# A change to a kernel

A Trainium2 kernel in Tile. Each change is traced through the code before it is run; then its result is given, and at the end why.

## The inputs

From the reference program:

~~~python
D_MODEL = 2048
BATCH = 1
SEQ = 512
DEPTH = 2
CHUNK = 64
N_META = 16
D_A = D_MODEL // 2
CONV_WIDTH = 31
H_B = 8
DH_B = D_MODEL // (2 * H_B)
D_C = D_MODEL // 8
H_IDX = 16
D_IDX = 64
TOPK_MAX = 256
Q_BLOCK = 128
N_BUCKETS = 32
MAX_DISTANCE = 128
D_MIX_EVEN = D_A + H_B * DH_B
EVEN_SPLITS = (D_A, D_A, D_A, H_B * DH_B, D_C, H_B * DH_B, H_IDX * D_IDX, D_IDX, H_IDX)
P_EVEN = sum(EVEN_SPLITS)
H_C = 16
DK_C = D_MODEL // H_C
DV_C = D_MODEL // H_C
D_REC = H_C * DK_C
N_EVEN = (DEPTH + 1) // 2
N_ODD = DEPTH // 2
RMS_EPS = 1e-6
LN_EPS = 1e-5
NEG_INF = -1e30
kernel_name = 'chunk_causal_hybrid_conv_dsa_hgrn2'
_drawn_inputs = setup_inputs
def setup_inputs(seed: int = 0) -> dict:
    key = jax.random.key(seed)
    ks = jax.random.split(key, 20)
    nrm = lambda k, shape, s: jax.random.normal(k, shape, jnp.float32) * s
    return {
        'x': nrm(ks[0], (BATCH, SEQ, D_MODEL), 1.0),
        'meta_tokens': nrm(ks[1], (N_META, D_MODEL), 1.0),
        'norm_gain': 1.0 + nrm(ks[2], (DEPTH, D_MODEL), 0.02),
        'final_norm_gain': 1.0 + nrm(ks[3], (D_MODEL,), 0.02),
        'rel_bias_table': nrm(ks[4], (N_BUCKETS, H_B), 0.5),
        'w_in_even': nrm(ks[5], (N_EVEN, D_MODEL, P_EVEN), D_MODEL ** -0.5),
        'conv_w': nrm(ks[6], (N_EVEN, CONV_WIDTH, D_A), CONV_WIDTH ** -0.5),
        'conv_b': nrm(ks[7], (N_EVEN, D_A), 0.01),
        'conv_ln_gain': 1.0 + nrm(ks[8], (N_EVEN, D_A), 0.02),
        'conv_ln_bias': nrm(ks[9], (N_EVEN, D_A), 0.01),
        'kv_norm_gain': 1.0 + nrm(ks[10], (N_EVEN, D_C), 0.02),
        'w_uk': nrm(ks[11], (N_EVEN, H_B, D_C, DH_B), D_C ** -0.5),
        'w_uv': nrm(ks[12], (N_EVEN, H_B, D_C, DH_B), D_C ** -0.5),
        'w_out_even': nrm(ks[13], (N_EVEN, D_MIX_EVEN, D_MODEL), D_MIX_EVEN ** -0.5),
        'w_in_odd': nrm(ks[14], (N_ODD, D_MODEL, 4 * D_REC), D_MODEL ** -0.5),
        'lb_logits': nrm(ks[15], (DEPTH, D_REC), 0.1),
        'rec_norm_gain': 1.0 + nrm(ks[16], (N_ODD, D_REC), 0.02),
        'w_out_odd': nrm(ks[17], (N_ODD, D_REC, D_MODEL), D_REC ** -0.5),
    }
def setup_inputs(seed=0):
    import zlib
    import numpy as np
    out = dict(_drawn_inputs(seed))
    spreads = {}
    factors = {'norm_gain': 2.893,
     'final_norm_gain': 8.64,
     'conv_b': 8.0,
     'conv_ln_gain': 31.73,
     'conv_ln_bias': 58.231,
     'kv_norm_gain': 8.0,
     'lb_logits': 8.0,
     'rec_norm_gain': 25.773}
    for name, (base, spread) in spreads.items():
        noise = np.random.default_rng([zlib.crc32(name.encode()), seed]).standard_normal(out[name].shape)
        drawn = base * np.exp(spread * noise) if base else spread * noise
        out[name] = __import__('jax').numpy.asarray(drawn.astype(out[name].dtype))
    for name, factor in factors.items():
        out[name] = (out[name] * factor).astype(out[name].dtype)
    return out
~~~

## The kernel

This version passes the check below. Parts that the changes do not touch are left out, as marked.

~~~python
import math
from contextlib import ExitStack
import numpy as np
import concourse.bass as bass
import concourse.bass_isa as bass_isa
import concourse.tile as tile
from concourse import mybir
from concourse._compat import with_exitstack
F32 = mybir.dt.float32
F32R = mybir.dt.float32r
F16 = mybir.dt.float16
U8 = mybir.dt.uint8
# ... lines 13 to 15 left out
OP = mybir.AluOpType
AX = mybir.AxisListType.X
SEQ = 512
NM = 16
T = SEQ + NM
HT = T // 2
D = 2048
KT = D // 128
HB = 8
NB = 4
TOPK = 128
CW = 31
# ... lines 28 to 33 left out
BOFF = 527
LEVELS = (1, 2, 4, 8, 16, 32, 64)
KS, QS = 2.0 ** 14, 1.0
EROLE = {"gt": "em", "gb": "em", "qh": "em", "rstd": "em", "u": "em",
         "z": "ec", "acc": "ec", "sq": "ec",
# ... lines 39 to 45 stand in the diff
V_CW = 48
V_CB = V_CW + 8 * CW
V_LG = V_CB + 8
V_LB = V_LG + 8
V_KV = V_LB + 8
# ... lines 51 to 54 left out
S_KW, S_QI, S_C, S_GLU, S_GQ, S_GA = 0, 3, 1, 11, 27, 43
# ... lines 56 to 58 left out
S_OO = S_G + 16
NS = S_OO + 16
@with_exitstack
def trunk_kernel(ctx: ExitStack, tc: tile.TileContext, x: bass.AP, w: bass.AP, wukv: bass.AP,
# ... lines 63 to 65 left out
    V, S, G, P, Q = nc.vector, nc.scalar, nc.gpsimd, nc.tensor, nc.sync
    def band(level):
        return tc.high_priority(level * 1000000)
    WGT, EVAC, SIDE, CONV = 5, 4, 3, 2
    consts = ctx.enter_context(tc.tile_pool(name="consts", bufs=1, side="left"))
    wpool = ctx.enter_context(tc.tile_pool(name="wpool", bufs=3, side="left"))
    main_ps = ctx.enter_context(tc.tile_pool(name="main_ps", bufs=3, space=bass.MemoryType.PSUM))
    side_ps = ctx.enter_context(tc.tile_pool(name="side_ps", bufs=3, space=bass.MemoryType.PSUM))
    dram = ctx.enter_context(tc.tile_pool(name="dram", bufs=1, space=bass.MemoryType.DRAM))
    def cst(shape, dt, name):
        return consts.tile(shape, dt, name=name, bufs=1)
    def ps1():
        return side_ps.tile([128, 512], F32, name="s1", bufs=4)
    def pso():
        return side_ps.tile([128, 512], F32, name="po", bufs=1)
# ... lines 81 to 84 left out
    Q.dma_start(vec, vecs)
    ident = cst([128, 128], F32, "ident")
    Q.dma_start(ident, ident_in)
# ... lines 88 to 95 left out
    ones_a = ones_of(1.0 / 1024, "ones_a")
    ones_h = cst([128, 128], F32R, "ones_h")
    S.activation(ones_h, ones_c, AF.Copy, scale=2.0)
# ... lines 99 to 102 left out
    eps_l = cst([128, 1], F32, "eps_l")
    V.memset(eps_l, LN_EPS)
    warm_in = wpool.tile([128, 1024], F16, name="wl", bufs=5)[:, :512]
    V.memset(warm_in, 1.0)
    warm = main_ps.tile([128, 512], F32, name="mps", bufs=3)
    for n in [512] * 10 + [264, 264, 512] * 6:
        P.matmul(warm[:, :n], warm_in[:, :128], warm_in[:, :n], start=True, stop=True)
# ... lines 110 to 117 left out
        V.tensor_scalar(u, total.bitcast(I32), 24, 23, op0=OP.logical_shift_right, op1=OP.logical_shift_left)
# ... lines 119 to 128 left out
    with band(WGT + 1):
        for i, (at, n) in enumerate(((V_G0, 16), (V_G1, 16), (V_LG, 8), (V_LB, 8), (V_KV, 2), (V_RG, 16))):
            V.tensor_reduce(vabs[:, i:i + 1], vec[:, at:at + n], axis=AX, op=OP.max, apply_absolute_value=True)
        V.memset(vabs[:, 6:], 0.0)
        all_sum(vmax, vabs, bass_isa.ReduceOp.absmax)
        V.tensor_tensor(vmax, vmax, vmax, op=OP.mult)
# ... lines 135 to 138 left out
        for i, at in enumerate((V_G0, V_G1)):
            V.tensor_scalar(gains[:, i, :], vec[:, at:at + 16], xscale[i][0], None, op0=OP.mult)
    stat = cst([128, 3, 16], F32, "stat")
    with band(WGT + 1):
        V.memset(stat, 0.0)
    with band(CONV):
        V.tensor_scalar(vec[:, V_CW:V_CB], vec[:, V_CW:V_CB], 0.5, None, op0=OP.mult)
    def load_raw(s, pieces=1):
        w32 = wpool.tile([128, 2048], F32, name="w32", bufs=3)
        n = 2048 // pieces
        for i in range(pieces):
            queued["Q"] = Q.dma_start(w32[:, i * n:(i + 1) * n], w[s, :, i * n:(i + 1) * n])
        return w32
    def square_sum(src, ss):
        junk = wpool.tile([128, 2048], BF16, name="junk", bufs=1)
        S.activation(junk[:, :src.shape[-1]], src, AF.Square, accum_out=ss)
# ... lines 155 to 160 left out
        V.tensor_scalar(inv, u, back, None, op0=OP.add)
        return sc.bitcast(F32), inv.bitcast(F32)
    def split_weights(src, sc):
        hi = wpool.tile([128, 1024], F16, name="wh", bufs=5)
        lo = wpool.tile([128, 1024], F16, name="wl", bufs=5)
        queued["S"] = S.activation(hi, src, AF.Identity, scale=sc)
        V.scalar_tensor_tensor(lo, src, sc, hi, op0=OP.mult, op1=OP.subtract)
        return hi, lo
    def behind(name):
        return tc.issue_after(queued[name].ins) if name in queued else ExitStack()
    def load(s, back, keep=None, known=None):
        w32 = load_raw(s)
        if known is None:
            ss = wpool.tile([128, 1], F32, name="ss", bufs=4)
            with behind("S"):
                square_sum(w32, ss)
            total = wpool.tile([128, 1], F32, name="tot", bufs=4) if keep is None else keep
            all_sum(total, ss)
            known = scales(total, back)
# ... lines 180 to 190 stand in the diff
        parts = [(p[:, :sl.stop - sl.start], sl) for p, sl in parts]
        with band(WGT):
            hi, lo, inv = load(s, back, keep, known)
        for n, half in enumerate(order):
            for o, sl in parts:
                for k in range(8):
                    kt = half * 8 + k
                    xh, xl = X[kt]
                    ws = slice(k * 128, k * 128 + 128)
                    if xh.shape[-1] == SEQ:
# ... lines 201 to 207 stand in the diff
        for w32, m, ring in todo:
            ring = [r or bank for r in ring]
            parts = [(r(), sl) for r, sl in zip(ring, columns(True))]
            jobs.append((w32, m, [(p[:, :sl.stop - sl.start], sl) for p, sl in parts]))
            with band(WGT):
# ... lines 213 to 216 left out
        for k in range(KT):
            for w32, m, parts in jobs:
                for o, sl in parts:
                    queued["P"] = P.matmul(o[:m], w32[:, k * 128:k * 128 + m], X[k][:, sl],
                                           start=k == 0, stop=k == KT - 1)
        return [parts for w32, m, parts in jobs]
    def put(dst, parts, inv):
        o = T - dst.shape[-1]
        for p, sl in parts:
            S.activation(dst[:, sl.start - o:sl.stop - o], p[:dst.shape[0]], AF.Identity, scale=inv)
    def evac(dst, parts, rstd):
        o = T - dst.shape[-1]
        for p, sl in parts:
            V.tensor_tensor(dst[:, sl.start - o:sl.stop - o], p[:dst.shape[0]], rstd[:dst.shape[0], sl],
                            op=OP.mult)
    def split_rounded(pool, src):
        xh = pool.tile([128, T], F32R, name="ch", bufs=2)
        xl = pool.tile([128, T], F32R, name="cl", bufs=2)
        S.activation(xh, src, AF.Identity)
        V.tensor_tensor(xl, src, xh.bitcast(F32), op=OP.subtract)
        return xh, xl
    def split(pair, src, scale):
        xh, xl = pair[:, 0, :], pair[:, 1, :]
        S.activation(xh, src, AF.Identity, scale=scale)
        V.scalar_tensor_tensor(xl, src, scale, xh, op0=OP.mult, op1=OP.subtract)
        return xh, xl
    def mean_bcast(ones, src, tmp, n=T, ring=(None, None)):
        pieces = []
        step = HT if n == T else n
        for o in range(0, n, step):
            p = (ring[len(pieces)] or ps1)()
            for j, s in enumerate(src):
                P.matmul(p[:, :step], ones, s[:, o:o + step], start=j == 0, stop=j == len(src) - 1)
            pieces.append((p[:, :step], slice(o, o + step)))
        return pieces
    def rstd_from(pieces, dst, eps, tmp=None):
        for p, sl in pieces:
            S.activation(dst[:, sl], p, AF.Ln, bias=eps)
            done = S.activation(dst[:, sl], dst[:, sl], AF.Exp, scale=-0.5)
            if tmp is not None:
                t = tmp[:, sl]
                S.activation(t, dst[:, sl], AF.Square)
                V.scalar_tensor_tensor(t, p, eps, t, op0=OP.add, op1=OP.mult)
                S.activation(t, t, AF.Identity, scale=-0.5, bias=c15)
                V.tensor_tensor(dst[:, sl], dst[:, sl], t, op=OP.mult)
        return done
    bdram = dram.tile([HB, 16, BL], F32, name="bdram")
    mbd = dram.tile([HB, 128, T], F32, name="mbd")
# ... lines 265 to 267 left out
    def sum_steps(sa, sb, d, first=0):
        k1, k2 = slice(first, first + 1024), slice(1024 - first, 2048 - first)
        a1, a2, b1, b2 = w[sa, :, k1], w[sa, :, k2], w[sb, :, k1], w[sb, :, k2]
        return [[(d[0], b1, 0), (d[2], a1, 0)], [(d[0], b2, 1), (d[2], b1, 1)], [(d[1], d[0], 0)],
                [(d[1], a1, 1)], [(d[3], d[1], 0)], [(d[3], a2, 1)]]
    def waves(first, sums, at=0):
        steps = [sum_steps(first + 2 * p, first + 2 * p + 1, d, at) for p, d in enumerate(sums)]
        return [t for h in range(len(sums) + 5) for p in range(len(sums)) if 0 <= h - p < 6 for t in steps[p][h - p]]
    def send(todo, n, name="G"):
        with band(CONV), behind(name):
            for _ in range(min(n, len(todo))):
                dst, src, add = todo.pop(0)
                G.dma_start(dst, src, accum_op=OP.add if add else OP.bypass)
    xp = ctx.enter_context(tc.tile_pool(name="xp", bufs=KT, side="left"))
    r1 = tc.tile_pool(name="r1", bufs=2, side="left")
    E = r1.__enter__()
    ev = ExitStack()
    epools = {"es": E, "ek": E}
    def et(shape, dt, name, bufs):
        return epools[EROLE.get(name, "es")].tile(shape, dt, name=name, bufs=bufs)
    for role in ("ec", "ei", "em"):
        epools[role] = ev.enter_context(tc.tile_pool(name=role, bufs=2, side="right"))
# ... lines 290 to 294 left out
    with band(WGT + 1):
        for k in range(KT):
            shape, name, bufs = STAGE[k]
            hin = et(shape, F32, name, bufs)
            if len(shape) > 2:
# ... lines 300 to 308 left out
    with band(EVAC):
        for k in range(KT):
# ... lines 311 to 314 left out
            else:
                sq = et([128, T], F32, "sq", 3)
# ... lines 317 to 321 left out
    with band(WGT):
        for k in range(KT):
            t = et([128, T], F32, "sq", 3)
            V.tensor_tensor(t, xin[k], rstd0, op=OP.mult)
            X0.append(split(xp.tile([128, 2, T], F16, name="x", bufs=KT), t, gains[:, 0, k:k + 1]))
# ... lines 327 to 330 left out
    def wk(t):
        return NM + 128 * (t + 1)
# ... lines 333 to 337 left out
    wiT = et([128, NB, NM], F32, "wiT", 1)
    with band(SIDE):
        p = ps1()
        with behind("P"):
          for t in range(NB):
            P.transpose(p[:, t * NM:(t + 1) * NM], kw[64:80, NM + 128 * t:NM + 128 * (t + 1)],
                        ident[64:80, 64:80])
        V.tensor_scalar(wiT.rearrange("p a b -> p (a b)"), p[:, :NB * NM], 1.0 / 32, None, op0=OP.mult)
# ... lines 346 to 348 left out
        kih = epools["ei"].tile([128, T], F32R, name="kih", bufs=1)
        kil = epools["ei"].tile([128, T], F32R, name="kil", bufs=1)
        S.activation(kih, ki, AF.Identity)
        V.tensor_tensor(kil[:64], ki[:64], kih[:64].bitcast(F32), op=OP.subtract)
        V.tensor_tensor(kil[64:], ki[64:], ki[64:], op=OP.subtract)
# ... lines 354 to 358 left out
    for j in range(2):
        c = et([128, T], F32, "gb", 2)
        with band(EVAC):
            evac(c, cps[j], rstd0)
        with band(SIDE):
            sq = et([128, T], F32, "sq", 3)
            S.activation(sq, c, AF.Square)
        cn.append(c)
        csq.append(sq)
    with band(SIDE):
# ... lines 369 to 371 left out
        V.tensor_copy(msk1[:, 0, 0:128:2], ident[:, 0:128:2])
# ... lines 373 to 375 left out
        for o in range(0, BL, 352):
# ... lines 377 to 379 left out
            p = ps1()
            P.matmul(p[:HB, :352], rt, oh[:32, :352], start=True, stop=True)
            S.activation(brow[:HB, :352], p[:HB, :352], AF.Copy)
            G.dma_start(bdram[:, :, o:o + 352], brow[:HB, None, :352].to_broadcast([HB, 16, 352]))
    CX = []
    with band(SIDE):
        rc = et([128, T], F32, "acc", 2)
        rstd_from(mean_bcast(ones_c, csq, None), rc, eps_r, et([128, T], F32, "sq", 3))
        for j in range(2):
            V.scalar_tensor_tensor(cn[j], cn[j], col(V_KV + j), rc, op0=OP.mult, op1=OP.mult)
            CX.append(split_rounded(E, cn[j]))
    blocks = [(0, NM)] + [(NM + 128 * b, 128) for b in range(NB)]
    def keys_values(pr):
        with band(WGT):
            w32 = wpool.tile([128, 2048], F32, name="w32", bufs=3)[:, :1024]
            Q.dma_start(w32, wukv[pr])
            hi = E.tile([128, 1024], F32R, name="uh", bufs=1)
            lo = E.tile([128, 1024], F32R, name="ul", bufs=1)
            S.activation(hi, w32, AF.Copy)
            V.tensor_tensor(lo, w32, hi.bitcast(F32), op=OP.subtract)
            ss = wpool.tile([128, 1], F32, name="ss", bufs=4)
            square_sum(w32[:, 512:], ss)
            all_sum(stat[:, 2, pr:pr + 1], ss)
        Ks = []
        for hh in range(2):
            Kh = et([128, T], F32, "Kh", 3)
            for half in range(2):
                sl = slice(half * HT, half * HT + HT)
                p = ps1()
                n = 0
                for k in range(2):
                    ws = slice((2 * hh + k) * 128, (2 * hh + k + 1) * 128)
                    for a, b in ((hi, 0), (hi, 1), (lo, 0)):
                        P.matmul(p[:, :HT], a[:, ws], CX[k][b][:, sl], start=n == 0, stop=n == 5)
                        n += 1
                S.activation(Kh[:, sl], p[:, :HT], AF.Copy, scale=128.0 ** -0.5)
            Ks.append(Kh)
        Vs = [et([128, 5, 128], F32, "Vt", 3) for _ in range(2)]
        for Vh in Vs:
            G.memset(Vh[:, 0, :], 0.0)
        for i, (s0, ns) in enumerate(blocks):
            p = ps1()
            n = 0
            for k in range(2):
                ws = slice(512 + k * 256, 512 + (k + 1) * 256)
                for a, b in ((hi, 0), (hi, 1), (lo, 0)):
                    P.matmul(p[:ns, :256], CX[k][b][:, s0:s0 + ns], a[:, ws], start=n == 0, stop=n == 5)
                    n += 1
            for hh in range(2):
                S.activation(Vs[hh][:ns, i, :], p[:ns, hh * 128:(hh + 1) * 128], AF.Copy)
        return Ks, Vs
    M = []
    for t in range(NB):
        m = et([128, wk(t)], F32, f"mask{t}", 1)
        with band(SIDE):
            G.memset(m, 0.0)
            G.memset(m[:64, wk(t) - 64:], NEG)
# ... lines 437 to 442 stand in the diff
        ql = wide(F32R)[:, :SEQ]
        lo, up = slice(0, 64), slice(64, 128)
        with band(EVAC):
            for q, hi, lw, hf, other in ((qa, qa, ql, lo, up), (qb, ql, qb, up, lo)):
                S.activation(hi[hf], ps[0][0][hf], AF.Identity, scale=inv[hf])
# ... lines 448 to 468 stand in the diff
                m8 = et([128, 8], F32, "m8", 2)
                V.max(m8, M[t])
# ... lines 471 to 476 stand in the diff
        g = et([128, T], F32, "gt", 3)
        with band(EVAC):
            for p, sl in ps:
                S.activation(g[:, sl], p, AF.Tanh, scale=inv)
        aside(i > 3)
# ... lines 482 to 490 left out
        eng = V
        with band(CONV):
            eng.tensor_scalar(z, u[:, :T], col(V_CW + i * CW), col(V_CB + i), op0=OP.mult, op1=OP.add)
            for j in range(1, CW):
# ... lines 495 to 514 stand in the diff
            L = e
            st = et([128, 4], F32, "st", 3)
            parts = ((0, W),) if W <= 512 else ((0, HT), (HT, W))
            for i, (s0, s1) in enumerate(parts):
                p = ps1()
                P.matmul(p[:nq, :s1 - s0], qh[:, q0:q0 + nq], Kh[:, s0:s1], start=True, stop=True)
                V.tensor_tensor_reduce(L[:nq, s0:s1], p[:nq, :s1 - s0], e[:nq, s0:s1], -1.0,
                                       st[:nq, i - 1:i] if i else BIG, OP.add, OP.min,
                                       st[:nq, i:i + 1])
            i = len(parts) - 1
            S.activation(L[:nq, :W], L[:nq, :W], AF.Exp, bias=st[:nq, i:i + 1], scale=-1.0,
                         accum_out=st[:nq, 2:3])
# ... lines 527 to 574 stand in the diff
    gasum = gaq[:, 3, :].bitcast(F32)
    seen = []
    left = [(S_GA + i, n) for i in range(8) for n in range(2)] + [(S_OE + i, n) for i in range(4) for n in range(2)]
    def foreseen(sl, src):
        with band(EVAC):
# ... lines 580 to 583 left out
    def foresee():
        with band(CONV), behind("S"):
            while seen:
                square_sum(*seen.pop(0))
            if left:
                s, n = left.pop(0)
                raw = wide()[:, :1024]
                S.dma_start(raw, w[s, :, 1024 * n:1024 * (n + 1)])
                seen.append((raw, gas[:, 23 - len(left):24 - len(left)]))
        if len(left) == 7:
            foreseen(slice(0, 8), gas[:, :16].rearrange("p (a b) -> p a b", b=2))
            V.tensor_scalar(gaq[:, 2, :8], gaq[:, 0, :8], back0, None, op0=OP.add)
    def aside(late):
# ... lines 597 to 623 stand in the diff
            for i in range(3):
                V.tensor_reduce(sums[:, i:i + 1], stat[:, i, :], axis=AX, op=OP.add)
            c = [sums[:, i:i + 1] for i in range(8)]
            sq = [vmax[:, i:i + 1] for i in range(6)]
            V.tensor_scalar(c[3], sq[2], 2048.0, None, op0=OP.mult)
            V.scalar_tensor_tensor(c[3], sq[3], 2.0, c[3], op0=OP.mult, op1=OP.add)
            V.tensor_tensor(c[3], c[3], c[0], op=OP.mult)
            V.scalar_tensor_tensor(c[4], c[2], 256.0, sq[4], op0=OP.mult, op1=OP.mult)
            V.tensor_tensor(c[4], c[4], c[1], op=OP.mult)
            V.tensor_tensor(c[3], c[3], c[4], op=OP.add)
            V.scalar_tensor_tensor(c[5], c[3], 16 * 2049.0, sq[0], op0=OP.mult, op1=OP.mult)
            mscale, mback = scale_from(c[5], "mx")
            V.tensor_scalar(c[6], mscale, 0.25, None, op0=OP.mult)
            V.tensor_scalar(c[7], mscale, 0.5, None, op0=OP.mult)
        return c[6], c[7], mback
    later = waves(S_OE, esum, 1024)
# ... lines 640 to 648 stand in the diff
    gasc, gainv = gaq[:, 1, :].bitcast(F32), gaq[:, 2, :].bitcast(F32)
    mxq = mix_scale()
    t1, t2 = slice(0, HT), slice(HT, T)
    XA = [None] * 8
    PA, PB, PC, PD = ([None] * 8 for _ in range(4))
    def stage(i):
        if i == 7:
            XA[i] = MB[0]
            return
        shape, dt, name, bufs = (([128, CW - 1 + T], F32, "u", 2), ([128, T], F32R, "kih", 1),
                                 ([128, T], F32R, "kil", 1))[(0, 0, 1, 2, 0, 0, 1)[i]]
        XA[i] = et(shape, dt, name, bufs)[:, :T].bitcast(F32)
        with band(SIDE), behind("B6" if i < 4 else "B7"):
            G.dma_start(XA[i], mbd[i])
    whole, parts = [], []
    def form(half=False):
        if half:
            return parts.pop(0)
        if not whole:
            return xp.tile([128, 2, T], F16, name="x", bufs=KT)
        return whole.pop(0)()
    def slot(name, shape, bufs, dt=F32):
        def get():
            t = et(shape, dt, name, bufs)
            if len(shape) > 2:
# ... lines 674 to 676 left out
    def attention_form(i):
        x = XA[i]
        with band(SIDE):
            V.tensor_tensor(x[:, t2], x[:, t1], x[:, t2], op=OP.subtract)
            if i % 2 == 0:
                pairs_of.append(wide().bitcast(F16).rearrange("p (c a b) -> p c a b", c=2, a=2))
            PA[i] = split(pairs_of[-1][:, i % 2], x, mxq[1])
    def mixed_forms(i):
        x, z = XA[i], MA[i]
        with band(SIDE):
            PB[i] = split(form(), z, mxq[0])
            V.scalar_tensor_tensor(z[:, t2], x[:, t2], 2.0, z[:, t2], op0=OP.mult, op1=OP.add)
            V.scalar_tensor_tensor(x[:, t1], x[:, t1], 2.0, z[:, t2], op0=OP.mult, op1=OP.subtract)
            V.tensor_tensor(z[:, t1], z[:, t1], z[:, t2], op=OP.subtract)
            PC[i] = split(form(), z, mxq[0])
            if not parts:
                last = xp.tile([128, 2, T], F16, name="x", bufs=KT).rearrange("p a b -> p (a b)")
                parts.extend(last[:, c * T:(c + 1) * T].rearrange("p (a b) -> p a b", a=2) for c in range(2))
            PD[i] = split(form(True), x[:, t1], mxq[0])
    pairs_of = []
    whole.extend(slot(n, [128, T], 2, F32R) for n in ("ch", "ch", "cl", "cl"))
    KV = [slot("Kh", [128, T], 3), slot("Vt", [128, 5, 128], 3)]
    whole.extend(KV * 2)
    whole.extend([slot("L", [128, T], 5)] * 4 + [slot("pt", [128, 5, 128], 2)] * 2 + KV)
    for name in ("uh", "ul"):
        u = E.tile([128, 1024], F32R, name=name, bufs=1).bitcast(F16)
# ... lines 703 to 710 stand in the diff
            attention_form(i)
        with band(SIDE):
            z = Z[i]
            V.tensor_tensor(z, z, rz, op=OP.mult)
            S.activation(z, z, AF.Identity, scale=col(V_LG + i), bias=col(V_LB + i))
            th = et([128, T], F32, "gt", 3)
            S.activation(th, z, AF.Tanh, scale=0.5)
            V.scalar_tensor_tensor(z, th, 1.0, z, op0=OP.add, op1=OP.mult)
            V.tensor_tensor(z, z, ga, op=OP.mult)
        MA.append(z)
# ... lines 721 to 726 stand in the diff
    up = tc.tile_pool(name="up", bufs=2, side="right", reuse_waits="tile")
    U = up.__enter__()
    rstd1 = r2p.tile([128, T], F32, name="rstd1", bufs=1)
    back1 = xscale[1][1]
    gss = r2p.tile([128, 16, 2], F32, name="gss", bufs=1)
# ... lines 732 to 734 left out
    def early_load(s):
        for o in (0, 1024):
            raw = ht([128, 1024], F32, "gw", 2)
            S.dma_start(raw, w[s, :, o:o + 1024])
            raws.append(raw)
    H1 = []
    HIN = []
    def residual0(name="h1", bufs=12):
        hin = U.tile([128, T], F32, name=name, bufs=bufs)
        G.dma_start(hin, x[len(HIN)])
        HIN.append(hin)
    with band(EVAC), behind("B7"):
        residual0("h0", 2)
        residual0("h0", 2)
# ... lines 749 to 751 left out
        residual0("h2", 2)
        residual0("h2", 2)
    spare = []
    def half_load(src):
        if not spare:
            t = wpool.tile([128, 2048], F32, name="w32", bufs=3)
            spare.extend((t[:, 1024:], t[:, :1024]))
        t = spare.pop()
        Q.dma_start(t, src)
        return t
    def product(p, ws, xs, start=True, stop=True, resume=True):
        hi, lo = ws
        for k in range(8):
            sl = slice(k * 128, k * 128 + 128)
            xh, xl = xs[k]
            for i, (wt, xt) in enumerate(((hi, xh), (hi, xl), (lo, xh))):
                P.matmul(p, wt[:, sl], xt, start=start and k == i == 0, stop=stop and k == 7 and i == 2,
                         skip_group_check=stop and not start and resume)
    def cut(X, sl):
        return [(xh[:, sl], xl[:, sl]) for xh, xl in X]
    def add(dst, p, scale):
        V.scalar_tensor_tensor(dst, p, scale, dst, op0=OP.mult, op1=OP.add)
    def first_square(n):
        nonlocal done
        if n == 0:
            done = S.activation(acc1, HIN[n], AF.Square)
        else:
            sq = U.tile([128, T], F32, name="sq1", bufs=2)
            done = S.activation(sq, HIN[n], AF.Square)
            V.tensor_tensor(acc1, acc1, sq, op=OP.add)
        S.dma_start(h1d[n], HIN[n])
    def fourth(src):
        t = U.tile([128, 1024], F32, name="w4", bufs=4)
        Q.dma_start(t, src)
        return t
    def pair_begin(p):
        w11, w12, w22 = w[S_OE + 2 * p, :, 1024:], w[S_OE + 2 * p, :, :1024], w[S_OE + 2 * p + 1, :, :1024]
        with band(WGT):
            w11, s1 = half_load(w11), half_load(esum[p][0])
# ... lines 791 to 796 left out
            else:
                w12, w22 = fourth(w12), fourth(w22)
                ss = wpool.tile([128, 4], F32, name="ss4", bufs=2)
                with behind("S"):
                    for i, v in enumerate((w11, s1, w12, w22)):
# ... lines 802 to 807 left out
            return (w11, s1, w12, w22), (sc, inv, ninv)
    def pair_corner(p, raw, scale, ring):
        sc, inv, ninv = scale
        with band(WGT):
            w11, s1 = split_weights(raw[0], sc), split_weights(raw[1], sc)
        with band(EVAC), behind("G"):
            while len(HIN) < min(KT, 2 * p + 4):
                residual0()
        ha, hb = HIN[2 * p], HIN[2 * p + 1]
        a, b, c = [ring()[:, :HT] for _ in range(3)]
        product(a, w11, x11)
        with band(EVAC):
            c1 = U.tile([128, T], F32, name="sq1", bufs=2)[:, :HT]
# ... lines 821 to 828 left out
    def pair_rest(p, raw, scale, banks, following):
# ... lines 830 to 833 left out
        with band(WGT):
            vs = [half_load(v) if p < 2 or i in (0, 2, 3) else v
                  for i, v in enumerate((d[1], raw[2], d[2], d[3], raw[3]))]
            s2, w12, s3 = [split_weights(v, sc) for v in vs[:3]]
        nxt = pair_begin(following) if following < 8 else None
        with band(WGT):
            s4, w22 = [split_weights(v, sc) for v in vs[3:]]
        for bank_, wt, xs, first, dst, scl in ((b, s2, u2, True, ha[:, t2], ninv), (a, w12, x21, False, ha[:, t1], inv),
                                               (b, s3, z3, False, hb[:, t2], inv), (c, s4, x22, False, ha[:, t2], inv),
                                               (b, w22, z4, False, hb[:, t1], inv)):
# ... lines 844 to 875 left out
    with band(WGT):
        for n in range(KT):
            t = U.tile([128, 1024], F32, name="w4", bufs=4)[:, :T]
            V.tensor_tensor(t, H1[n], rstd1, op=OP.mult)
            X1.append(split(xp.tile([128, 2, T], F16, name="x", bufs=KT), t, gains[:, 1, n:n + 1]))
# ... lines 881 to 883 left out
    def ht(shape, dt, name, bufs=1):
        return hp.tile(shape, dt, name=name, bufs=bufs)
# ... lines 886 to 888 left out
        V.tensor_tensor(lmx, l0, l1, op=OP.max)
        loglb = ht([128, 16], F32, "loglb")
        log1m = ht([128, 16], F32, "log1m")
        V.tensor_tensor(loglb, l1, lmx, op=OP.subtract)
        V.tensor_tensor(log1m, l0, lmx, op=OP.subtract)
# ... lines 894 to 897 left out
        V.tensor_tensor(le0, le0, le1, op=OP.add)
        S.activation(le0, le0, AF.Ln)
        V.tensor_tensor(loglb, loglb, le0, op=OP.subtract)
        V.tensor_tensor(log1m, log1m, le0, op=OP.subtract)
# ... lines 902 to 917 left out
        S.activation(hi, src, AF.Copy, scale=scale)
        V.scalar_tensor_tensor(lo, src, scale, hi, op0=OP.mult, op1=OP.subtract)
    def pairs(out, kh, kl, qh, ql):
        P.matmul(out, kh, qh, start=True, stop=False)
        P.matmul(out, kh, ql, start=False, stop=False)
        return P.matmul(out, kl, qh, start=False, stop=True)
    def rec_head(h, fz, q, v):
# ... lines 925 to 927 left out
        S.activation(a, a, AF.Exp, scale=-1.0)
        S.activation(a, a, AF.Ln, bias=1.0)
        b = ht([128, T], F32, "tb", 2)
        V.scalar_tensor_tensor(b, fz, 0.0, a, op0=OP.max, op1=OP.add)
        k = ht([128, T], F32, "k", 2)
        S.activation(k, b, AF.Exp, scale=-1.0, bias=log1m[:, hc])
        V.scalar_tensor_tensor(a, fz, 0.0, a, op0=OP.min, op1=OP.subtract)
# ... lines 935 to 939 left out
        S.activation(sg, sg, AF.Exp, scale=-1.0)
        S.activation(sg, sg, AF.Ln, bias=1.0)
        S.activation(sg, sg, AF.Exp, scale=-1.0)
        V.tensor_tensor(q, q, sg, op=OP.mult)
# ... lines 944 to 954 left out
        def parts(slot, m, kall, q0):
            kh, kl, qh, ql = cur
# ... lines 957 to 959 left out
        def products():
            kh, kl, qh, ql = cur
            p = ps1()
            def slot(i):
                for j in range(NB):
                    ks, qs = slice(128 * j, 128 * (j + 1)), slice(64 * j, 64 * (j + 1))
                    last = pairs(p[:, 256 * i + 64 * j:256 * i + 64 * (j + 1)], kh[:, i, ks], kl[:, i, ks],
# ... lines 967 to 972 left out
        for li, m in enumerate(LEVELS):
# ... lines 974 to 983 left out
            else:
                parts(1 - li % 2, m, False, qup)
                if li % 2 == 0:
                    p = products()
                    for i in range(2):
                        mm = m // 2 if i == 0 else m
# ... lines 990 to 1029 left out
        sq = ht([128, SEQ], F32, "sg", 2)
# ... lines 1031 to 1033 left out
        sl = ht([128, SEQ], F32R, "sl", 1)
        V.tensor_tensor(sl, sq, sh.bitcast(F32), op=OP.subtract)
        rs = ht([128, SEQ], F32, "rs", 1)
        p = ps1()
        P.matmul(p, ones_h, sh, start=True, stop=False)
        P.matmul(p, ones_h, sl, start=False, stop=True)
        rstd_from([(p, slice(0, SEQ))], rs, eps_r)
        V.tensor_tensor(on, o, rs, op=OP.mult)
# ... lines 1042 to 1051 left out
        for dst, i in ((fz, 0), (q, 1), (v, 2)):
# ... lines 1053 to 1084 left out
        V.tensor_reduce(gsum, gss, axis=AX, op=OP.add)
# ... lines 1086 to 1091 left out
        V.tensor_scalar(ginv, gu, back1, None, op0=OP.add)
# ... lines 1093 to 1114 left out
        sl = slice(4 * c, 4 * c + 4)
# ... lines 1116 to 1151 left out
    def add_square(n, sl, gain=True):
        h2 = H2[n]
        if n == 0:
            S.activation(acc2[:, sl], h2[:, sl], AF.Square)
            sq = None
        else:
            sq = ht([128, SEQ], F32, "q", 2)
            last = S.activation(sq[:, sl], h2[:, sl], AF.Square)
# ... lines 1160 to 1174 left out
    def pair_stripes(n):
        p = n // 2
        w11, s1, s2, w12, s3, s4, w22 = pair_weights(p)
# ... lines 1178 to 1199 left out
        product(b, s3, z3, start=False)
        with band(EVAC):
            add(hb[:, t2], b, inv)
        product(c, s4, x22, start=False)
# ... lines 1204 to 1212 left out
    with band(WGT):
        for n in (KT - 2, KT - 1):
            residual(n)
        W = {n: load(S_OO + n, oback, known=(osc[:, 7:8], oinv[:, 7:8])) for n in (KT - 2, KT - 1)}
    for c in range(2):
        tk = slice(c * HS, (c + 1) * HS)
        for n in (KT - 2, KT - 1):
            p = bank()[:, :HS]
            hi, lo, inv = W[n]
# ... lines 1222 to 1226 left out
        with band(EVAC):
            sq, last = got
# ... lines 1229 to 1238 left out
        with band(EVAC if c else SIDE):
            at = 0
# ... lines 1241 to 1244 left out
                    o = wpool.tile([128, 2048], F32, name="w32", bufs=3)
# ... lines 1246 to 1259 left out
def _layout(inputs):
# ... lines 1261 to 1266 left out
    at = 0
# ... lines 1268 to 1312 left out
def kernel(**inputs):
# ... lines 1314 to 1319 left out
    for name in _ORDER:
        arrays[f"in_{name}_dram"] = lay[name]
        args.append(nc.dram_tensor(f"in_{name}_dram", lay[name].shape,
                                   mybir.dt.from_np(lay[name].dtype), kind="ExternalInput").ap())
    args.append(nc.dram_tensor("out_0_dram", (KT, 128, SEQ), F32, kind="ExternalOutput").ap())
# ... lines 1325 to 1329 left out
~~~

## The check

Each version is built for the chip and then run in the instruction-level simulator with its race detector on. The run must end, and the outputs must be finite and agree with the reference within bounds. A version can fail by a data race, a semaphore race, a deadlock, NaN or inf, wrong values, a read of memory that it has not written, or a refusal by the build. The simulator fills memory that was never written with NaN and refuses most reads of bytes that still belong to an earlier tile. Tile gives a tile its slot at its first write; tiles of one tag take their slots in the order in which the code first writes them, while other ready work may be reordered; a deadlock over slots is found when the kernel is built.

## Change 1, to the kernel above

~~~diff
--- before.py
+++ after.py
@@ -39,7 +39,7 @@
          "Kh": "ek", "Vt": "ek",
          "kih": "ei", "kil": "ei", "wiT": "ei", "ki": "ei", "rt": "ei", "m8": "ei",
          "mask0": "ei", "mask1": "ei", "mask2": "ei", "mask3": "ei"}
-EVEN = "g0 s0 g1 s1 g2 s2 g3 s3 s4 s5 s6 s7 k0 k1 k2 k3 h0 h1 h2 g4 g5 h3 g6 h4 h5 g7 n0 h6 h7".split()
+EVEN = "g0 s0 g1 s1 g2 s2 g3 s3 s4 s5 s6 s7 k0 k1 k2 k3 h0 h1 h2 g4 g5 h3 g6 h4 g7 h5 n0 h6 h7".split()
 STAGE = ([([128, T], "z", 8)] * 8 + [([128, T], "Kh", 3)] * 3 + [([128, 5, 128], "Vt", 3)] * 3
          + [([128, T], "L", 5)] * 2)
 V_G0, V_G1, V_GF = 0, 16, 32
@@ -180,11 +180,23 @@
         sc, inv = known
         halves = [split_weights(w32[:, 1024 * n:1024 * (n + 1)], sc) for n in range(2)]
         return [h[0] for h in halves], [h[1] for h in halves], inv
+    flow, clock, tasks = [], [0.0], []
+    def at(us, job):
+        tasks.append((us, len(tasks), job))
+    def catch_up(last=False):
+        tasks.sort(key=lambda v: v[:2])
+        while tasks and (last or tasks[0][0] < clock[0]):
+            us, _, job = tasks.pop(0)
+            after = next((i for t, i in flow if t >= us), None)
+            with tc.issue_after(after.ins) if after is not None else ExitStack():
+                job()
+            tasks.sort(key=lambda v: v[:2])
     def bank():
         return main_ps.tile([128, 512], F32, name="mps", bufs=3)
     def columns(wide):
         return (slice(0, HT), slice(HT, T)) if wide else (slice(NM, T),)
     def stripe(s, X, back, wide=True, order=(0, 1), ring=None, keep=None, known=None):
+        catch_up()
         cols = columns(wide)
         ring = [r or bank for r in ring or (None, None)]
         parts = [(r(), sl) for r, sl in zip(ring, cols)]
@@ -201,7 +213,9 @@
                         sl = slice(0, SEQ)
                     P.matmul(o, hi[half][:, ws], xh[:, sl], start=n == 0 and k == 0, stop=False)
                     P.matmul(o, hi[half][:, ws], xl[:, sl], start=False, stop=False)
-                    P.matmul(o, lo[half][:, ws], xh[:, sl], start=False, stop=n == 1 and k == 7)
+                    mm = P.matmul(o, lo[half][:, ws], xh[:, sl], start=False, stop=n == 1 and k == 7)
+                    clock[0] += 3 * o.shape[-1] / 2350
+                    flow.append((clock[0], mm))
         return parts, inv
     def raw_stripes(X, gain, todo):
         jobs = []
@@ -437,6 +451,7 @@
         M.append(m)
     def scores(j):
         ps, inv = stripe(S_QI + j, X0, back0, wide=False)
+        catch_up()
         send(later, 2)
         qab = E.tile([128, 2 * SEQ], F32R, name=("uh", "ul")[j % 2], bufs=1)
         qa, qb = qab[:, :SEQ], qab[:, SEQ:]
@@ -448,21 +463,23 @@
                 V.scalar_tensor_tensor(lw[hf], ps[0][0][hf], inv[hf], hi[hf].bitcast(F32),
                                        op0=OP.mult, op1=OP.subtract)
                 G.dma_start(q[other], ql[hf])
-        with band(SIDE):
-            for t in range(NB):
-                for hh in range(2):
-                    h, W = 2 * j + hh, wk(t)
-                    q = (qa, qb)[hh]
-                    qs = slice(128 * t, 128 * (t + 1))
-                    for s0, s1 in (((0, W),) if W <= 512 else ((0, HT), (HT, W))):
-                        p = ps1()
-                        se = max(s1, s0 + 256)
-                        P.matmul(p[:, :se - s0], q[:, qs], kih[:, s0:se], start=True, stop=False)
-                        P.matmul(p[:, :se - s0], q[:, qs], kil[:, s0:se], start=False, stop=True)
-                        r = et([128, T], F32, "sq", 3)
-                        S.activation(r[:, :s1 - s0], p[:, :s1 - s0], AF.Relu)
-                        V.scalar_tensor_tensor(M[t][:, s0:s1], r[:, :s1 - s0], wiT[:, t, h:h + 1],
-                                               M[t][:, s0:s1], op0=OP.mult, op1=OP.add)
+        def dots(t, hh):
+            h, W = 2 * j + hh, wk(t)
+            q = (qa, qb)[hh]
+            qs = slice(128 * t, 128 * (t + 1))
+            with band(SIDE):
+                for s0, s1 in (((0, W),) if W <= 512 else ((0, HT), (HT, W))):
+                    p = ps1()
+                    se = max(s1, s0 + 256)
+                    P.matmul(p[:, :se - s0], q[:, qs], kih[:, s0:se], start=True, stop=False)
+                    P.matmul(p[:, :se - s0], q[:, qs], kil[:, s0:se], start=False, stop=True)
+                    r = et([128, T], F32, "sq", 3)
+                    S.activation(r[:, :s1 - s0], p[:, :s1 - s0], AF.Relu)
+                    V.scalar_tensor_tensor(M[t][:, s0:s1], r[:, :s1 - s0], wiT[:, t, h:h + 1],
+                                           M[t][:, s0:s1], op0=OP.mult, op1=OP.add)
+        for t in range(NB):
+            for hh in range(2):
+                at(clock[0] + 7.0 + 1.2 * (2 * t + hh), lambda t=t, hh=hh: dots(t, hh))
     def select(t):
         with band(SIDE):
             for _ in range(TOPK // 8):
@@ -471,6 +488,8 @@
                 V.match_replace(M[t], m8, M[t], TAKEN)
             V.tensor_scalar(M[t], M[t], -2e38, NEG, op0=OP.is_gt, op1=OP.mult)
             V.memset(M[t][:64, wk(t) - 64:], NEG)
+    def select_later(t):
+        at(clock[0] + 9.0 + 2.4 * t, lambda: select(t))
     Z = []
     def glu(i):
         ps, inv = stripe(S_GLU + 2 * i, X0, half0)
@@ -495,20 +514,24 @@
                 eng.scalar_tensor_tensor(z, u[:, j:j + T], col(V_CW + i * CW + j), z,
                                          op0=OP.mult, op1=OP.add)
         Z.append(z)
-    def gate(s, dst, keep=None, known=None):
+    def gate(s, name, keep=None, known=None):
         ps, inv = stripe(s, X0, back0, keep=keep, known=known)
+        catch_up()
+        dst = et([128, T], F32, name, 2)
         a = et([128, T], F32, "gt", 3)
         with band(EVAC):
             put(a, ps, inv)
             S.activation(dst, a, AF.Tanh, scale=0.5)
             V.scalar_tensor_tensor(dst, dst, 1.0, a, op0=OP.add, op1=OP.mult)
+        return dst
     MB = []
     def attend(h, qh, gb, Kh, Vt):
-        o = pso()
+        state = {}
+        base = clock[0]
         def softmax(t, nq, q0, W):
             e = et([128, T], F32, "L", 5)
             queued[f"B{h}"] = G.dma_start(e[:nq, :W], bias_rows(h, q0, nq, 0, W))
-            if t is not None:
+            if t < NB:
                 queued["B"] = G.dma_start(e[:, :W], M[t], accum_op=OP.add)
                 if h >= 6:
                     send(later, 1, "B")
@@ -527,48 +550,69 @@
             V.reciprocal(st[:nq, 3:4], st[:nq, 2:3])
             S.activation(L[:nq, :W], L[:nq, :W], AF.Identity, scale=st[:nq, 3:4])
             return L
-        for t in range(NB):
-            q0, W = NM + 128 * t, wk(t)
-            L = softmax(t, 128, q0, W)
-            pt = et([128, 5, 128], F32, "pt", 2)
-            p = ps1()
-            for j in range(t + 1):
-                P.transpose(p[:, j * 128:(j + 1) * 128], L[:, NM + 128 * j:NM + 128 * (j + 1)], ident)
-            S.activation(pt[:, 1:t + 2, :], p[:, :128 * (t + 1)], AF.Copy)
-            p = ps1()
-            P.transpose(p[:, :128], L[:, :128], ident)
-            S.activation(pt[:, 0, :], p[:, :128], AF.Copy)
-            for j in range(t + 2):
-                P.matmul(o[:, 128 * t:128 * (t + 1)], Vt[:, j, :], pt[:, j, :],
-                         start=j == 0, stop=j == t + 1)
-        mb = et([128, T], F32, "L", 5)
-        V.tensor_tensor(mb[:, NM:], o, gb[:, NM:], op=OP.mult)
-        L = softmax(None, NM, 0, NM)
-        p = ps1()
-        P.transpose(p[:NM, :NM], L[:NM, :NM], ident[:NM, :NM])
-        pt = et([128, 5, 128], F32, "pt", 2)
-        V.tensor_copy(pt[:NM, 0, :NM], p[:NM, :NM])
-        p = ps1()
-        P.matmul(p[:, :NM], Vt[:NM, 0, :], pt[:NM, 0, :NM], start=True, stop=True)
-        V.tensor_tensor(mb[:, :NM], p[:, :NM], gb[:, :NM], op=OP.mult)
-        if h < 7:
-            Q.dma_start(mbd[h], mb)
-        else:
-            MB.append(mb)
+        def rows(t):
+            with band(SIDE):
+                if t == NB:
+                    state[t] = softmax(t, NM, 0, NM)
+                else:
+                    state[t] = softmax(t, 128, NM + 128 * t, wk(t))
+        def turn(t):
+            L = state[t]
+            with band(SIDE):
+                pt = et([128, 5, 128], F32, "pt", 2)
+                p = ps1()
+                if t == NB:
+                    P.transpose(p[:NM, :NM], L[:NM, :NM], ident[:NM, :NM])
+                    V.tensor_copy(pt[:NM, 0, :NM], p[:NM, :NM])
+                else:
+                    for j in range(t + 1):
+                        P.transpose(p[:, j * 128:(j + 1) * 128], L[:, NM + 128 * j:NM + 128 * (j + 1)], ident)
+                    S.activation(pt[:, 1:t + 2, :], p[:, :128 * (t + 1)], AF.Copy)
+                    p = ps1()
+                    P.transpose(p[:, :128], L[:, :128], ident)
+                    S.activation(pt[:, 0, :], p[:, :128], AF.Copy)
+            state[t] = pt
+        def values(t):
+            pt = state[t]
+            with band(SIDE):
+                if t < NB:
+                    if t == 0:
+                        state["o"] = pso()
+                    for j in range(t + 2):
+                        P.matmul(state["o"][:, 128 * t:128 * (t + 1)], Vt[:, j, :], pt[:, j, :],
+                                 start=j == 0, stop=j == t + 1)
+                    if t == NB - 1:
+                        mb = state["mb"] = et([128, T], F32, "L", 5)
+                        V.tensor_tensor(mb[:, NM:], state["o"], gb[:, NM:], op=OP.mult)
+                    return
+                mb = state["mb"]
+                p = ps1()
+                P.matmul(p[:, :NM], Vt[:NM, 0, :], pt[:NM, 0, :NM], start=True, stop=True)
+                V.tensor_tensor(mb[:, :NM], p[:, :NM], gb[:, :NM], op=OP.mult)
+                if h < 7:
+                    Q.dma_start(mbd[h], mb)
+                else:
+                    MB.append(mb)
+        for t in range(NB + 1):
+            start = base + 3.0 + 3.6 * t
+            at(start, lambda t=t: rows(t))
+            at(start + 5.5, lambda t=t: turn(t))
+            at(start + 8.5, lambda t=t: values(t))
     def head(h):
-        if h % 2 == 0:
+        def both():
             with band(SIDE):
                 kv.append(keys_values(h // 2))
-        gb = et([128, T], F32, "gb", 2)
-        gate(S_GQ + 2 * h, gb, stat[:, 1, h:h + 1])
+        if h % 2 == 0:
+            at(clock[0] + (10.0 if h else 17.5), both)
+        gb = gate(S_GQ + 2 * h, "gb", stat[:, 1, h:h + 1])
         aside(True)
         ps, inv = stripe(S_GQ + 2 * h + 1, X0, back0)
+        catch_up()
         aside(True)
         qh = et([128, T], F32, "qh", 2)
         with band(EVAC):
             put(qh, ps, inv)
-        with band(SIDE):
-            attend(h, qh, gb, kv[-1][0][h % 2], kv[-1][1][h % 2])
+        attend(h, qh, gb, kv[-1][0][h % 2], kv[-1][1][h % 2])
     kv = []
     gas = cst([128, 24], F32, "gas")
     gaq = cst([128, 4, 10], I32, "gaq")
@@ -597,27 +641,35 @@
         send(later, 1 if late else 2)
         if late:
             foresee()
+    rz = None
     def layer_norm():
-        with band(CONV):
-            zs = et([128, T], F32, "acc", 2)
-            V.tensor_tensor(zs, Z[0], Z[1], op=OP.add)
-            for i in range(2, 8):
-                V.tensor_tensor(zs, zs, Z[i], op=OP.add)
-            mu = et([128, T], F32, "acc", 2)
-            for p, sl in mean_bcast(ones_a, [zs], None):
-                S.activation(mu[:, sl], p, AF.Copy)
-            vs_ = et([128, T], F32, "acc", 2)
-            for i in range(8):
-                V.tensor_tensor(Z[i], Z[i], mu, op=OP.subtract)
-                if i == 0:
-                    S.activation(vs_, Z[i], AF.Square)
-                else:
-                    sq = et([128, T], F32, "sq", 3)
-                    S.activation(sq, Z[i], AF.Square)
-                    V.tensor_tensor(vs_, vs_, sq, op=OP.add)
-            rz = et([128, T], F32, "acc", 2)
-            rstd_from(mean_bcast(ones_a, [vs_], None), rz, eps_l)
-        return rz
+        def mean():
+            with band(CONV):
+                zs = et([128, T], F32, "acc", 2)
+                V.tensor_tensor(zs, Z[0], Z[1], op=OP.add)
+                for i in range(2, 8):
+                    V.tensor_tensor(zs, zs, Z[i], op=OP.add)
+                mu = et([128, T], F32, "acc", 2)
+                for p, sl in mean_bcast(ones_a, [zs], None):
+                    S.activation(mu[:, sl], p, AF.Copy)
+                vs_ = et([128, T], F32, "acc", 2)
+                for i in range(8):
+                    V.tensor_tensor(Z[i], Z[i], mu, op=OP.subtract)
+                    if i == 0:
+                        S.activation(vs_, Z[i], AF.Square)
+                    else:
+                        sq = et([128, T], F32, "sq", 3)
+                        S.activation(sq, Z[i], AF.Square)
+                        V.tensor_tensor(vs_, vs_, sq, op=OP.add)
+            return vs_
+        def spread(vs_):
+            nonlocal rz
+            with band(CONV):
+                rz = et([128, T], F32, "acc", 2)
+                rstd_from(mean_bcast(ones_a, [vs_], None), rz, eps_l)
+        kept = []
+        at(clock[0] + 18.0, lambda: kept.append(mean()))
+        at(clock[0] + 38.0, lambda: spread(kept[0]))
     def mix_scale():
         with band(SIDE):
             sums = cst([128, 8], F32, "mxb")
@@ -640,9 +692,9 @@
     for step in EVEN:
         what, i = step[0], int(step[1:])
         if what == "n":
-            rz = layer_norm()
+            layer_norm()
         else:
-            {"g": glu, "s": scores, "k": select, "h": head}[what](i)
+            {"g": glu, "s": scores, "k": select_later, "h": head}[what](i)
     while left or seen:
         foresee()
     foreseen(slice(8, 10), gas[:, 16:].rearrange("p (a b) -> p a b", b=4))
@@ -703,8 +755,7 @@
         parts.extend(u[:, c * T:(c + 1) * T].rearrange("p (a b) -> p a b", a=2) for c in range(3))
     MA = []
     for i in range(8):
-        ga = et([128, T], F32, "gb", 2)
-        gate(S_GA + i, ga, known=(gasc[:, i:i + 1], gainv[:, i:i + 1]))
+        ga = gate(S_GA + i, "qh", known=(gasc[:, i:i + 1], gainv[:, i:i + 1]))
         for n in ((0, 1, 2, 3), (4,), (5,), (), (), (), (6,), (7,))[i]:
             stage(n)
         if i < 6:
@@ -721,6 +772,7 @@
         if i >= 6:
             attention_form(i)
         mixed_forms(i)
+    catch_up(True)
     ev.close()
     r2 = tc.tile_pool(name="r2", bufs=1, side="right", reuse_waits="tile")
     r2p = r2.__enter__()
~~~

### Trace

1. The diff, hunk by hunk.
 - `EVEN`: `g7` moves ahead of `h5`.
 - Task list: new `flow, clock, tasks`, `at`, `catch_up`, and a `catch_up()` at the head of `stripe`. Each third matmul adds `3 * o.shape[-1] / 2350` to the clock.
 - `scores`: `dots(t, hh)` is deferred. It touches `uh`/`ul`, `kih`, `kil`, `sq`, `s1` and `M[t]`.
 - `select_later` defers `select`.
 - `gate` allocates `dst` itself, after `catch_up()`.
 - `attend` is split into `rows`, `turn` and `values`, touching `L`, `st`, `pt`, `s1`, `po`, `mbd` and `MB`.
 - `head` defers `keys_values` (`Kh`, `Vt`, `uh`, `ul`, `kv`).
 - `layer_norm` is split into `mean` and `spread` (`acc`), with `rz` as `nonlocal`.
 - The last gates take tag `qh` in place of `gb`. `catch_up(True)` stands before `ev.close()`.

2. The clock. A wide stripe has 2 halves x 2 column parts x 8 k = 32 increments of 3*264/2350 = 0.337, so 10.78. A narrow stripe has 16 increments of 3*512/2350 = 0.654, so 10.46. Tasks run sorted by time when their time is below the clock. `key=lambda v: v[:2]` keeps functions out of the comparison. No printed job calls `stripe`, so `catch_up` does not re-enter.

3. Names. Is `at` still the function when it is called? The loops `for i, (at, n)` and `for i, at in enumerate((V_G0, V_G1))` run before `def at`. `waves(..., at=0)` is a parameter. The printed `at = 0` in the output loop follows every call. `rz = None` sits in the kernel body, so `nonlocal rz` binds. The lambdas bind `t=t` and `hh=hh`, and `j`, `h` are per-call locals. Closed as far as the printed lines go.

4. `dots` against its operands. `qab` alternates `uh`, `ul` with `bufs=1`. Let C be the clock after stripe s_j. The last `dots` is at C + 7 + 1.2*7 = C + 15.4. The next `qab` of that name comes two score stripes later, at C + 20.9 for the dense run s4..s7. `scores` calls `catch_up()` before writing it, so all reads of the old tile are traced first. The early interleaved steps leave more room.

5. `select` after the last `dots`. All of k0..k3 see the clock C of s7. For t=0, `dots` are at 7.0 and 8.2, select at 9.0. For t=1: 9.4, 10.6, then 11.4. For t=2: 11.8, 13.0, then 13.8. For t=3: 14.2, 15.4, then 16.2. Each mask is complete before `V.max(m8, M[t])`, and s6's work is older still. Head 0's first `rows` needs the masks at C + 21.57 + 3, so they are thresholded.

6. `kv[-1]` in `head`. Could it be empty or old? For h=0, `both` is at C + 17.5. After two stripes the clock is C + 21.57, and the second `catch_up()` runs it before `attend(... kv[-1] ...)`. For h=2, 4, 6 it is at +10.0 and runs in `gate` at +10.78. For odd h no new pair has been added. The right pair is captured each time.
 `uh` and `ul` in `keys_values(0)` displace the tiles of s6 and s7, whose last `dots` are at 15.4, before 17.5.

7. `Kh` and `Vt`, three slots and two per pair. Pair 1's first tile takes the spare slot; its second needs head 0's. With B the base of head 0, its last task is `values(4)` at B + 3 + 14.4 + 8.5 = B + 25.9. `keys_values(1)` is at B + 21.57 + 10 = B + 31.57, later. Pair 2 needs the tiles of heads 1 and 2, which are finished by then. Pair 3 needs heads 3 and 4: from head 4's base to head 6 lie `g7` and `h5`, so those are finished too.

8. `gb` and `qh`, two slots each. Head h+2 writes its `gb` at B + 21.57 + 10.78 = B + 32.35 at the earliest, after B + 25.9. Its `qh` comes later still. For the last gates, `ga` 0 is written at B7 + 10.78 and displaces head 6's `qh`, whose last `rows` is at B6 + 17.4, before B7. `ga` 1 is written at B7 + 21.57 and displaces head 7's, last read by `rows(4)` at B7 + 17.4. Under the old tag `gb` this would have preceded `values(4)` at B7 + 25.9; the changed tag avoids exactly that.

9. `L`, five slots, order r0 r1 r2 r3 r4 mb. `mb` is written at B + 22.3, r4 at B + 17.4. The next head's r0 is at B + 24.57, before the old `values(4)`, which of the `L` tiles touches `mb` only; `mb` is recent and stays. `turn(t)` is at start + 5.5, when at most r(t) and r(t+1) are live. `pt`: `turn(t)` start + 5.5, `values(t)` start + 8.5, `turn(t+1)` start + 9.1, so two slots suffice; across heads, the old `turn(4)` and `values(4)` end at B + 25.9, before the next `turn(0)` at B + 30.07.

10. PSUM. `po` has one slot. `state["o"]` is first written at B + 11.5 and read into `mb` at B + 22.3; the next head's `values(0)` is at B + 33.07. The Trainium skill page on PSUM says a starting matmul clears written bits over a whole bank, not data. Each 128-column group of `o` finishes inside one `values(t)` before the next starts, so no open sum loses its bits. `s1` tiles stay inside single jobs.

11. `issue_after(after.ins)`. The edge makes a job's TensorE instructions follow a matmul already traced. Can that matmul wait on the job? Its bank and weight slots are freed by evacuations and matmuls traced before it. The gate's evacuation follows the job in trace order, but the chosen matmul does not need that evacuation. No cycle.

12. `layer_norm`. `n0` stands after `g7`, so `Z` has 8 entries. `mean` at N + 18 runs within `h6`; `spread` at N + 38 runs at the end of `h7`, N + 43.1. The final loop reads `rz` afterwards. `acc` order is zs, mu, vs_, rz: vs_ takes zs's slot after its sum is read, rz takes mu's after the eight subtractions. No printed user of `acc` falls between.

13. The mix stage. `stage(0..3)` reads `mbd[0..3]`, long written, behind `"B6"`. `stage(4)` at i=1 uses `"B7"`, last set by `rows(4)` at B7 + 17.4. `stage(5)` and `stage(6)` follow written heads. `stage(7)` takes `MB[0]`, appended at B7 + 25.9, before i=2's forms. `Kh` and `Vt` forms start at i=2, clock B7 + 32.35, after head 7's last reads. `whole` then takes four `L` tiles beside `mb`: five slots. `mix_scale` reads `stat[:, 2, :]` after all four `keys_values` were traced.

14. The `later` list is still popped in order; head 7's four sends now fall after the step loop but before `catch_up(True)` and `pair_begin`. The definition of `wide` is left out; its printed uses keep their order apart from small shifts.

15. Weighing. The riskiest new accesses are the displaced slots: `qh` by `ga` 1 (21.57 against 17.4) and `kv[-1]` for head 0 (21.57 against 17.5). Both close by the `catch_up()` placed after the stripe and before the allocation or capture. Every deferred writer checked precedes its reader. The forecast is a pass; the remaining doubt lies in scheduler slot pressure and left-out lines.

Verdict before the run: it passes the check (chance of passing: 86 in 100).

### Result

The version passed the check.

## Why change 1 passed

A near version deadlocked:

~~~text
DeadlockException: Deadlock detected!
Tile Vt_3973 (needed by I-3975, InstMemset from kernel.py::433) is waiting for a slot of tag 'Vt' (without tag= or offset=, a tile's tag is its name) of pool 'r1' (bufs=3); all of that tag's slots are held by Vt_3039, Vt_3040, Vt_3972.
Tile ul_2998 (needed by I-3000, InstTensorTensor from kernel.py::413) is waiting for a slot of tag 'ul' (without tag= or offset=, a tile's tag is its name) of pool 'r1' (bufs=1); all of that tag's slots are held by ul_2759.
[cut]
~~~

From that version to this one:

~~~diff
--- before.py
+++ after.py
@@ -604,8 +604,9 @@
                 kv.append(keys_values(h // 2))
         if h % 2 == 0:
-            at(clock[0] + 10.0, both)
+            at(clock[0] + (10.0 if h else 17.5), both)
         gb = gate(S_GQ + 2 * h, "gb", stat[:, 1, h:h + 1])
         aside(True)
         ps, inv = stripe(S_GQ + 2 * h + 1, X0, back0)
+        catch_up()
         aside(True)
         qh = et([128, T], F32, "qh", 2)
~~~

Deciding point: tag `ul`, `bufs=1`. `scores(7)` puts its `qab` there, and its deferred `dots` read it until clock C + 7 + 1.2*7 = C + 15.4. `keys_values(0)` takes the same slot for `lo`. Here `both` for head 0 is at C + 17.5, so every `dots` is traced first. The `catch_up()` after head 0's second stripe, at C + 21.57, runs `both` before `attend(... kv[-1] ...)` evaluates.

The near version used C + 10.0. The catch-up at C + 10.78 then traced `keys_values(0)` before five `dots` of s7 (10.6, 11.8, 13.0, 14.2, 15.4). The message fits: `ul_2998`, needed by a TensorTensor, waits while `ul_2759` holds the only slot. The old tile's release needs the late `dots`; these likely stand behind `keys_values(0)` for `s1` slots, whose tiles are first written in code order, and its products need `lo`. The `Vt_3973` wait is likely downstream: pair 1 needs a slot that stalled head 0 keeps. The cut message does not print the whole cycle.

With 17.5 alone, `both` would not have run when `kv[-1]` was read for head 0 (not run).

The deciding rule, that a tile's release depends on all its accessors and slots go in first-write order, comes from Tile's stated behaviour and agrees with the message.

On a chip. No chip run of this version is shown, and a pass in the simulator leaves that open.

The trace in hindsight. The forecast was right. Step 6 decided it: it set head 0's `both` at 17.5 against the last `dots` at 15.4 and placed the append at 21.57, before the capture. Step 4 supplied the 15.4. Recounted, the stripe costs (10.78 wide, 10.46 narrow) and the margins of steps 7 to 9 hold. Steps 3 and 14 rested partly on left-out lines, for later uses of `at` and for `wide`. The build and run settle the open doubt of step 15 about slot pressure, and step 11's claim of no cycle.

To carry over. When work is deferred by a time key, compare the key of each job that takes a `bufs=1` slot with the last key of the jobs that still read the old tile, and check that a catch-up runs the job before its result is captured.
